# A change to a kernel

A Trainium2 kernel in Tile. Each change is traced through the code before it is run; then its result is given, and at the end why.

## The inputs

From the reference program:

~~~python
D_MODEL = 1024
BATCH = 1
SEQ = 512
DEPTH = 2
MEM_LEN = 256
GRID_W = 64
CHUNK = 128
Q_BLOCK = 128
EPS = 1e-6
GM_GROUPS = 4
GM_GROUP_DIM = 128
GM_WIDTH = GM_GROUPS * GM_GROUP_DIM
HEAD_DIM = 64
N_Q_HEADS = 8
N_KV_HEADS = 2
Q_PER_KV = N_Q_HEADS // N_KV_HEADS
ATT_WIDTH = N_Q_HEADS * HEAD_DIM
KV_WIDTH = N_KV_HEADS * HEAD_DIM
ROPE_THETA = 10000.0
MIX_WIDTH = GM_WIDTH + ATT_WIDTH
IN_WIDTH = 2 * GM_WIDTH + ATT_WIDTH + 2 * KV_WIDTH
SPLITS = (GM_WIDTH, 2 * GM_WIDTH, 2 * GM_WIDTH + ATT_WIDTH, 2 * GM_WIDTH + ATT_WIDTH + KV_WIDTH)
X_HEADS = 4
X_HEAD_DIM = D_MODEL // X_HEADS
N_EXPERTS = 16
EC_FACTOR = 2
EXPERT_FF = 1024
PLE_DIM = 256
N_EVEN = (DEPTH + 1) // 2
N_ODD = DEPTH // 2
RWKV_HEADS = 8
RWKV_HEAD_DIM = 64
RWKV_WIDTH = RWKV_HEADS * RWKV_HEAD_DIM
DECAY_RANK = 64
ICLR_RANK = 64
GATE_RANK = 128
RWKV_SHIFT_COLS = 3 * RWKV_WIDTH + DECAY_RANK + ICLR_RANK
RWKV_COLS = RWKV_SHIFT_COLS + GATE_RANK
RWKV_GN_EPS = 64e-5
HYENA_COLS = 3 * HYENA_WIDTH
def setup_inputs(seed=0):
    out = dict(first_inputs(seed))
    for name, value in second_inputs(seed + 1).items():
        if name != "x":
            out[name + "_2"] = value
    return out
def setup_inputs(seed=0):
    import zlib
    import numpy as np
    out = dict(_drawn_inputs(seed))
    spreads = {}
    factors = {'xattn_norm_g': 4.101,
     'mem_norm_g': 3.825,
     'rwkv_w_up_2': 2.758,
     'rwkv_a0_2': 6.008,
     'rwkv_ln_w_2': 8.0,
     'rwkv_ln_b_2': 8.0,
     'hy_f_freq_2': 2.73,
     'na_norm_2': 8.0,
     'na_q_g_2': 8.0,
     'na_k_g_2': 8.0,
     'na_rpb_2': 8.0,
     'ffn_norm_2': 4.071,
     'ffn_conv_b_2': 4.104,
     'ple_norm_2': 150.154}
    for name, (base, spread) in spreads.items():
        noise = np.random.default_rng([zlib.crc32(name.encode()), seed]).standard_normal(out[name].shape)
        drawn = base * np.exp(spread * noise) if base else spread * noise
        out[name] = jnp.asarray(drawn.astype(out[name].dtype))
    for name, factor in factors.items():
        out[name] = (out[name] * factor).astype(out[name].dtype)
    return out
~~~

## The kernel

This version passes the check below. Parts that the changes do not touch are left out, as marked.

~~~python
import math
from contextlib import ExitStack, contextmanager, nullcontext
import numpy as np
import concourse.bass as bass
import concourse.tile as tile
from concourse import mybir
from concourse.masks import make_identity
F32 = mybir.dt.float32
F32R = mybir.dt.float32r
I32 = mybir.dt.int32
AF = mybir.ActivationFunctionType
OP = mybir.AluOpType
AX = mybir.AxisListType
PSUM = bass.MemoryType.PSUM
P = 128
L = 512
D = 1024
KT = D // P
TT = L // P
EPS = 1e-6
W = 256
# ... lines 22 to 41 left out
def prepare(f):
# ... lines 43 to 72 left out
    mk = []
    for j in (0, 1, 3):
        c = 16 * j + cq
        cs = np.clip(c - 8, 0, 48)
        col = 16 * j - 8 + fr_
# ... lines 78 to 137 left out
class Kern:
    def __init__(self, tc, ctx, d):
# ... lines 140 to 143 left out
        self.dram = ctx.enter_context(tc.tile_pool(name="dram", bufs=1, space=bass.MemoryType.DRAM))
# ... lines 145 to 149 left out
        self.ident = self.const.tile([P, P], F32, name="ident")
# ... lines 151 to 155 left out
    def pool(self, name, bufs=1, side=None, **kw):
        return self.tc.tile_pool(name=name, bufs=bufs, side=side, reuse_waits="tile", **kw)
    @contextmanager
    def base(self, name, xsrc, slots=8):
# ... lines 160 to 196 left out
    def bank(self, tag):
        return self.ps.tile([P, 512], F32, name=tag, tag=tag, bufs=self.banks[tag])
# ... lines 199 to 206 left out
    def split(self, hi, lo, src, scale=None):
# ... lines 208 to 214 left out
    def weight(self, src, kt=KT, w=W):
        nc = self.nc
        n = -(-kt * w // 1024)
        hi = self.wsp.tile([P, kt, w], F32R, name="whi", tag="whi")
        lo = self.wsp.tile([P, kt, w], F32R, name="wlo", tag="wlo")
        for i in range(n):
            sl = slice(i * kt // n, (i + 1) * kt // n)
            raw = self.wraw.tile([P, kt // n, w], F32, name="wraw", tag="wraw")
# ... lines 223 to 229 left out
        nc.tensor.matmul(out, st[0], mv[0], start=first, stop=False)
        nc.tensor.matmul(out, st[0], mv[1], start=False, stop=False)
        self.last = nc.tensor.matmul(out, st[1], mv[0], start=False, stop=last).ins
    def x_split(self, g, src=None, kt=KT):
        src = self.xT if src is None else src
        hi = self.xs.tile([P, kt, L], F32R, name="xhi", tag="xhi", bufs=1)
        lo = self.xs.tile([P, kt, L], F32R, name="xlo", tag="xlo", bufs=1)
# ... lines 237 to 248 left out
        ps = self.sm()
# ... lines 250 to 264 left out
        self.perm, self.router, self.waiting, self.n_seen = perm, router, [], 0
# ... lines 266 to 283 left out
        nc, ps = self.nc, self.acc
# ... lines 285 to 295 left out
        self.waiting = []
# ... lines 297 to 329 left out
        ps = (bank or self.sm)()
# ... lines 331 to 340 left out
        ps = self.mm()[:, 0:n]
# ... lines 342 to 345 left out
    def linear_m(self, wsrc, tiles, x, evict, kt=KT):
# ... lines 347 to 358 left out
        ps = self.mm()
# ... lines 360 to 375 left out
    def mix(self, l):
        nc, tc, d = self.nc, self.tc, self.d
        with self.pool(f"mix{l}", 1) as pool, self.pool(f"mixt{l}", 2) as tp:
# ... lines 379 to 391 left out
            for i, s in ((0, 0.125), (1, 1.0)):
                A = pool.tile([P, TT, 32, 2], F32, name=f"ropeA{i}")
                B = pool.tile([P, TT, 32, 2], F32, name=f"ropeB{i}")
# ... lines 395 to 420 left out
            for h0, h1 in ((8, 10), (0, 8)):
# ... lines 422 to 429 left out
                A, B = tabs[0 if h0 == 0 else 1]
                for t in range(TT):
                    q = qk[:, t, h0:h1, :]
                    t1 = tp.tile([P, n, 64], F32, name="rt1", tag="ut", bufs=4)
# ... lines 434 to 459 left out
            def ev_u(m, ps):
                t1 = tp.tile([P, L], F32, name="ut", tag="ut", bufs=4)
# ... lines 462 to 472 left out
            for g in range(4):
# ... lines 474 to 477 left out
                t1 = tp.tile([P, TT, P], F32, name="gmt", tag="ut", bufs=4)
# ... lines 479 to 507 left out
            for b, src in ((0, uT), (1, atT)):
                _, bc = self.stats(src, 4, 512)
# ... lines 510 to 526 left out
        ps = self.tp()
# ... lines 528 to 534 left out
    def mem_kv(self, l, lean=False):
        nc, d = self.nc, self.d
        with self.pool(f"memw{l}", 2, side="right") as wsp, self.pool(f"memr{l}", 2 if lean else 4, side="right") as ring, \
                self.pool(f"mem{l}", side="right") as pool, self.pool(f"memt{l}", 2, side="right") as tp:
            env = dict(wsp=wsp, wraw=ring, **(self.aside() if lean else {}))
            with self.using(**env):
# ... lines 541 to 546 left out
                nxt = self.weight(d["xa_kv"][l, 0])
            yield
            kd = self.dram.tile([P, KT, 256], F32, name=f"kd{l}")
            vd = self.dram.tile([P, 2, D], F32, name=f"vd{l}")
# ... lines 551 to 558 left out
            for c in range(8):
                w = nxt
                for s in range(2):
                    with self.using(**env):
                        if s == 0 and c < 7:
                            nxt = self.weight(d["xa_kv"][l, c + 1])
# ... lines 565 to 572 left out
    def xattn(self, l):
        nc, tc, d = self.nc, self.tc, self.d
        with self.pool(f"xa{l}", 1) as pool, self.pool(f"xat{l}", 2) as tp:
# ... lines 576 to 586 left out
            def ev_q(m, ps):
                t1 = self.tmp.tile([P, L], F32, name="qt", tag="sq")
# ... lines 589 to 627 left out
    def moe(self, l, fill):
        nc, tc, d = self.nc, self.tc, self.d
        E, S = 16, 64
# ... lines 631 to 686 left out
                slot = rp.tile(shp, F32, name="slot")
# ... lines 688 to 802 left out
    def ffn(self, i):
        nc, tc, d = self.nc, self.tc, self.d
        with self.pool(f"ffn{i}", 1) as pool, self.pool(f"ffnt{i}", 2) as tp:
            x = self.x_split(f"ffn_g{i}")
            self.norms()
            def conv(m, ps, acc):
                us = tp.tile([P, L], F32, name="us", tag="us")
# ... lines 810 to 841 left out
    def ple(self, i):
        nc, tc, d = self.nc, self.tc, self.d
        with self.pool(f"ple{i}", 1) as pool, self.pool(f"plet{i}", 2) as tp:
# ... lines 845 to 856 left out
            def ev(m, ps):
                t1 = tp.tile([P, L], F32, name="pg", tag="pg")
# ... lines 859 to 869 left out
                self.add_x(m, t1)
# ... lines 871 to 874 left out
    def na(self):
        nc, tc, d = self.nc, self.tc, self.d
        with self.pool("na", 1) as pool:
            hi = self.xs.tile([P, KT, L], F32R, name="xhi", tag="xhi", bufs=1)
            lo = self.xs.tile([P, KT, L], F32R, name="xlo", tag="xlo", bufs=1)
            for k in range(KT):
                g = self.vec("na_g", k)
                src = self.by_col(self.xT[:, k, :])
                h = hi[:, k, :].rearrange("p (c r) -> p c r", r=8)
                nc.scalar.activation(h, src, AF.Copy, scale=g)
                nc.vector.scalar_tensor_tensor(lo[:, k, :].rearrange("p (c r) -> p c r", r=8), src, g, h.bitcast(F32),
# ... lines 886 to 889 left out
            def ev(c, t, ps):
# ... lines 891 to 894 left out
                else:
                    sl = slice((c - 8) * W, (c - 7) * W)
                    up = slice(0, 64) if t == 0 else slice(64, P)
# ... lines 898 to 910 left out
            with self.weights("na0"):
                self.linear_tm(d["na_w"], range(8), (hi, lo), ev)
                for i in range(2):
                    ss = pool.tile([P, TT, 16], F32, name=f"nass{i}")
                    rinv = pool.tile([P, TT, 16], F32, name=f"nari{i}")
                    for t in range(TT):
                        for hh in range(2):
                            sq = self.tmp.tile([P, 8, 64], F32, name="nasq", tag="sq")
                            nc.scalar.activation(sq, qk[i][:, t, hh * 8:hh * 8 + 8, :], AF.Square)
                            nc.vector.tensor_reduce(ss[:, t, hh * 8:hh * 8 + 8], sq, axis=AX.X, op=OP.add)
# ... lines 921 to 924 left out
                    for t in range(TT):
                        eng = nc.vector if t % 2 else nc.gpsimd
                        eng.tensor_tensor(qk[i][:, t], qk[i][:, t], rinv[:, t].unsqueeze(2).to_broadcast([P, 16, 64]), op=OP.mult)
                self.linear_tm(d["na_w"], range(8, 12), (hi, lo), ev)
            with self.pool("naa", 1) as ap, self.pool("nat", 2) as tp:
                kz = [[ap.tile([P, 2, L], F32R, name=f"nakz{b}{i}") for i in range(2)] for b in range(2)]
                for b in range(2):
                    for i in range(2):
                        for e in range(2):
                            half = slice(64, P) if e == 0 else slice(0, 64)
                            nc.gpsimd.memset(kz[b][i][half, e, :].bitcast(F32), 0.0)
                oh = self.xs.tile([P, KT, L], F32R, name="xhi", tag="xhi", bufs=1)
                ol = self.xs.tile([P, KT, L], F32R, name="xlo", tag="xlo", bufs=1)
                def prep(pr):
                    hs = slice(2 * pr, 2 * pr + 2)
                    ps = self.fl()
                    for t in range(TT):
                        nc.tensor.transpose(ps[:, t * P:(t + 1) * P], qk[1][:, t, hs, :].rearrange("p a c -> p (a c)"), self.ident)
                    kh, kl = kz[pr % 2]
                    for e in range(2):
                        r = slice(e * 64, e * 64 + 64)
                        self.split(kh[r, e, :], kl[r, e, :], ps[r, :], self.vec("na_kg", 0)[r])
                    ps = self.fl()
                    for t in range(TT):
                        nc.tensor.transpose(ps[:, t * P:(t + 1) * P], qk[0][:, t, hs, :].rearrange("p a c -> p (a c)"), self.ident)
# ... lines 950 to 953 left out
                nxt = prep(0)
                for pr in range(8):
                    hs = slice(2 * pr, 2 * pr + 2)
                    qh, ql, kh, kl = nxt
                    if pr < 7:
                        nxt = prep(pr + 1)
                    po = self.sm()
                    sums = tp.tile([P, TT, 2], F32, name="nasm", tag="nasm")
                    for j in range(TT):
# ... lines 963 to 965 left out
                        nc.tensor.matmul(s, sel, mask[:, (0, 1, 1, 2)[j], f0 * 8:f0 * 8 + n].unsqueeze(1).to_broadcast([16, 2, n]),
# ... lines 967 to 970 left out
                        nc.vector.tensor_tensor(pe, s, bias[:, hs, f0 * 8:f0 * 8 + n], op=OP.add)
                        nm = tp.tile([P, 2], F32, name="nanm", tag="nanm", bufs=4)
                        nc.vector.tensor_reduce(nm, pe, axis=AX.X, op=OP.max, negate=True)
# ... lines 974 to 979 left out
                        for ci, (a, b, _) in enumerate(pieces):
                            for e in range(2):
                                nc.tensor.transpose(tps[0:b - a, ci, e, :], pe[:, e, a:b], self.ident)
                        cp = nc.vector.tensor_copy if j == 1 else nc.scalar.copy
                        if n == 256:
                            cp(PT, tps)
                        else:
                            for ci, (a, b, _) in enumerate(pieces):
                                cp(PT[0:b - a, ci], tps[0:b - a, ci])
                        for e in range(2):
                            h = 2 * pr + e
                            for ci, (a, b, vi) in enumerate(pieces):
                                nc.tensor.matmul(po[:, j * P + e * 64:j * P + e * 64 + 64], PT[0:b - a, ci, e, :],
                                                 vs[0:b - a, vi, h * 64:h * 64 + 64], start=(ci == 0), stop=(ci == 1))
                    nc.vector.reciprocal(sums, sums)
                    o = tp.tile([P, TT, 2, 64], F32, name="nao", tag="nape", bufs=3)
                    nc.vector.tensor_tensor(o, po.rearrange("p (t e c) -> p t e c", t=TT, e=2),
                                            sums.unsqueeze(3).to_broadcast([P, TT, 2, 64]), op=OP.mult)
                    ps = self.sm()
                    for t in range(TT):
                        nc.tensor.transpose(ps[:, t * P:(t + 1) * P], o[:, t].rearrange("p e c -> p (e c)"), self.ident)
# ... lines 1001 to 1008 left out
    def mix2_begin(self, late, xd):
        nc = self.nc
        self.xs = late.enter_context(self.pool("xs0", side="right"))
# ... lines 1012 to 1014 left out
        self.rbc = self.xs.tile([P, L], F32, name="rbc")
        nc.scalar.copy(self.rbc, bc)
# ... lines 1017 to 1019 left out
    def mix2(self, x, late):
        nc, tc, d = self.nc, self.tc, self.d
        H = 64
        yd = self.dram.tile([2, 4, P, L], F32, name="yd")
        hd = self.dram.tile([8, P, L], F32, name="hd")
        ad = self.dram.tile([4, P, L], F32, name="ad")
        with self.pool("m2c") as pool, self.pool("m2r", 2) as self.wraw, \
                self.psum("m2", mm=2, ea=2, iv=2, st=1, py=1):
            hp = 0
            rw = Rwkv(self, pool, ad)
            zd = rw.zd = self.dram.tile([12, P, L], F32, name="zd")
            with self.pool("m2w", 2, side="right") as self.wsp, self.pool("m2h", 2, side="right") as tp:
# ... lines 1032 to 1038 stand in the diff
                    nc.scalar.activation(acc, us, AF.Identity, bias=self.vec("hb", j), scale=w[1])
                    nc.vector.scalar_tensor_tensor(acc[:, 1:L], us[:, 0:L - 1], w[0], acc[:, 1:L], op0=OP.mult, op1=OP.add)
                    nc.vector.scalar_tensor_tensor(acc[:, 0:L - 1], us[:, 1:L], w[2], acc[:, 0:L - 1], op0=OP.mult, op1=OP.add)
                    if j < 4:
                        nc.sync.dma_start(hd[j], acc)
                    elif j < 8:
                        s1[j - 4] = acc
                    else:
# ... lines 1047 to 1053 stand in the diff
                rw.begin()
                for _ in rw.elementwise(0):
                    pass
                rw.values(0)
                rw.products(0)
                rw.inverse(0)
# ... lines 1060 to 1101 stand in the diff
                        nc.tensor.transpose(ps[:, t * P:(t + 1) * P], sT[:, t * P:(t + 1) * P], self.ident)
# ... lines 1103 to 1109 stand in the diff
                        fh, fl = self.weight(d["four"][ft, part], TT, P)
                        for k in range(TT):
# ... lines 1112 to 1118 stand in the diff
                        nc.vector.tensor_copy(re[0:1, 1, :], t1[0:1, 1, :])
                        nc.vector.memset(t1[0:1, :, :], 0.0)
                    nc.vector.tensor_tensor(re[:, 0, :], re[:, 0, :], t1[:, 1, :], op=OP.subtract)
                    nc.vector.tensor_tensor(re[:, 1, :], re[:, 1, :], t1[:, 0, :], op=OP.add)
                    for part in range(2):
                        nc.sync.dma_start(yd[part, ft, :, cs], re[:, part, :])
    def mix2_end(self, hd, yd, ad):
        nc, d = self.nc, self.d
        with self.pool("m2o") as pool, self.weights("m2o"), self.pool("m2ot", 2) as tp:
            hi = pool.tile([P, KT, L], F32R, name="chi")
            lo = pool.tile([P, KT, L], F32R, name="clo")
            with self.pool("m2y") as yp:
                Yf = [yp.tile([P, 8, L], F32R, name=f"Yf{i}") for i in range(2)]
                for part in range(2):
                    for k in range(0, 4, 2):
                        raw = self.wraw.tile([P, 2, L], F32, name="yraw", tag="wraw")
                        nc.sync.dma_start(raw, yd[part, k:k + 2].rearrange("k p c -> p k c"))
                        sl = slice(4 * part + k, 4 * part + k + 2)
                        self.split(Yf[0][:, sl, :], Yf[1][:, sl, :], raw)
                g = [self.weight(d["ifour"][h]) for h in range(2)]
                for ct in range(4):
                    xs = tp.tile([P, 2, L], F32, name="xs2", tag="xs2")
                    nc.sync.dma_start(xs[:, 0], hd[ct])
                    nc.sync.dma_start(xs[:, 1], hd[4 + ct])
                    nc.scalar.activation(xs[:, 1], xs[:, 1], AF.Copy, scale=self.vec("hbias", ct))
                    sl = slice(ct * P, (ct + 1) * P)
                    ps = self.mm()
                    for h in range(2):
                        for k in range(KT):
                            self.mm3(ps[:, h * W:(h + 1) * W], (Yf[0][:, k, sl], Yf[1][:, k, sl]),
                                     (g[h][0][:, k, :], g[h][1][:, k, :]), k == 0, k == KT - 1)
                    nc.vector.scalar_tensor_tensor(xs[:, 1], ps, self.rn[:, ct:ct + 1], xs[:, 1], op0=OP.mult, op1=OP.add)
                    nc.vector.tensor_tensor(xs[:, 1], xs[:, 1], xs[:, 0], op=OP.mult)
                    if self.dbg:
                        nc.vector.tensor_copy(self.xT[:, 4 + ct, :], xs[:, 1])
                    self.split(hi[:, 4 + ct, :], lo[:, 4 + ct, :], xs[:, 1])
            for k in range(4):
# ... lines 1156 to 1159 left out
                self.split(hi[:, k, :], lo[:, k, :], a)
# ... lines 1161 to 1163 left out
            self.linear_fm(d["mx_o"], range(4), (hi, lo), self.add_x)
    def hyena_kernel(self):
# ... lines 1166 to 1168 left out
        with self.pool("hkw", 2, side="right") as wsp, self.pool("hkr", 2, side="right") as ring, \
                self.pool("hk", side="right") as pool, self.pool("hkt", 2, side="right") as tp:
            env = dict(wsp=wsp, wraw=ring, **self.aside())
# ... lines 1172 to 1196 left out
            hp = [pool.tile([P, TT, 512], F32R, name=f"hp{i}") for i in range(2)]
            hm = [pool.tile([P, TT, 512], F32R, name=f"hm{i}") for i in range(2)]
            acc = pool.tile([P, 512], F32, name="hsum")
            for t in range(TT):
                dec = ring.tile([P, 512], F32, name="dec", tag="wraw")
# ... lines 1202 to 1214 left out
                for pair, op in ((hp, OP.add), (hm, OP.subtract)):
# ... lines 1216 to 1219 left out
            with self.using(**env):
                nxt = self.weight(d["four"][0, 0], TT, P)
# ... lines 1222 to 1227 left out
            for ft in range(4):
                for part, ker in enumerate((hp, hm)):
                    fh, fl = nxt
                    with self.using(**env):
                        if (ft, part) != (3, 1):
                            nxt = self.weight(d["four"][ft + part, 1 - part], TT, P)
# ... lines 1234 to 1237 left out
                    nc.scalar.copy(o, ps)
                    if part == 1 and ft == 0:
                        ps = self.fl()
                        for k in range(TT):
                            self.mm3(ps[0:1, :], (fh[:, k, 0:1], fl[:, k, 0:1]), (hp[0][:, k, :], hp[1][:, k, :]), k == 0, k == TT - 1)
                        nc.scalar.copy(o[0:1, :], ps[0:1, :])
                    nc.scalar.dma_start(self.cd[:, part, ft, :], o)
                    yield
class Rwkv:
    def __init__(self, K, pool, ad):
        self.K, self.pool, self.ad = K, pool, ad
        nc, d = K.nc, K.d
        H = 64
        t = lambda name, shape, dt=F32: pool.tile([P] + shape, dt, name=name)
        self.amask = t("amask", [2, 192])
        nc.scalar.dma_start(self.amask, d["amask"])
        self.lmask = t("lmask", [2, H], I32)
        nc.scalar.dma_start(self.lmask, d["lmask"])
        self.rst = t("rst", [L])
        nc.scalar.dma_start(self.rst, d["rst"].partition_broadcast(P))
        self.bones = t("bones", [P])
        nc.scalar.dma_start(self.bones, d["bones"])
        self.hsel = pool.tile([2, P], F32, name="hsel")
        nc.scalar.dma_start(self.hsel, d["hsel"])
        self.I2 = t("I2", [H])
        for e in range(2):
            hs = slice(e * H, e * H + H)
            nc.vector.tensor_copy(self.I2[hs, :], K.ident[hs, hs])
        self.omu = t("omu", [26])
# ... lines 1267 to 1287 stand in the diff
        return self.K.bank("ea")
    def iv(self):
        return self.K.bank("iv")
    def st(self):
        return self.K.bank("st")
    def ev(self, m, ps):
        K, nc = self.K, self.K.nc
        if m == 13:
            nc.vector.tensor_tensor(self.gd, ps, K.rbc, op=OP.mult)
# ... lines 1297 to 1299 left out
        nc.vector.tensor_tensor(z, ps, K.rbc, op=OP.mult)
        self.z[m] = z
    def shifted(self, out, z, dr, col):
        K, nc = self.K, self.K.nc
        m = K.vec("mu", 13 * dr + col)
        nc.scalar.activation(out, z, AF.Copy, scale=self.omu[:, 13 * dr + col:13 * dr + col + 1])
# ... lines 1306 to 1308 left out
            nc.vector.scalar_tensor_tensor(out[:, 0:L - 1], z[:, 1:L], m, out[:, 0:L - 1], op0=OP.mult, op1=OP.add)
    def begin(self):
        nc = self.K.nc
        for dr in range(2):
            self.shifted(self.wad[dr], self.z[12], dr, 12)
            nc.scalar.activation(self.wad[dr][0:64, :], self.wad[dr][0:64, :], AF.Tanh)
    def elementwise(self, pr):
        K, nc, d = self.K, self.K.nc, self.K.d
        c0 = math.exp(-0.5)
# ... lines 1318 to 1325 stand in the diff
                self.z[m] = self.pool.tile([P, L], F32, name="z", tag="z", bufs=3)
                nc.sync.dma_start(self.z[m], self.zd[m])
        zk, zr, zv = self.z[4 + pr], self.z[pr], self.z[8 + pr]
        bon = self.bons[pr] = t_("bon", bufs=2)
        for dr in range(2):
            psw = self.ea()
            nc.tensor.matmul(psw, lora[0:H, dr, :], self.wad[dr][0:H, :], start=True, stop=True)
            psa = self.ea()
            nc.tensor.matmul(psa, lora[H:P, dr, :], self.wad[dr][H:P, :], start=True, stop=True)
# ... lines 1335 to 1337 left out
            kd, rd, vd = t_("kd"), t_("rd"), t_("vd", bufs=2)
            self.shifted(kd, zk, dr, 4 + pr)
            self.shifted(rd, zr, dr, pr)
            self.shifted(vd, zv, dr, 8 + pr)
            sq = t_("t1")
            nc.scalar.activation(sq, kd, AF.Square, scale=K.vec("k_k", pr))
            ps = self.ea()
# ... lines 1345 to 1349 left out
            ps = self.ea()
            for t in range(TT):
                nc.tensor.transpose(ps[0:2, t * P:(t + 1) * P], kn[:, 2 * t:2 * t + 2], K.ident)
            knT = self.pool.tile([2, L], F32, name="knT", tag="ce", bufs=1)
            nc.scalar.copy(knT, ps[0:2, :])
            ps = self.ea()
            nc.tensor.matmul(ps, self.hsel, knT, start=True, stop=True)
            kk = t_("kk")
            nc.vector.scalar_tensor_tensor(kk, kd, K.vec("k_k", pr), ps, op0=OP.mult, op1=OP.mult)
            ks = t_("t1")
            nc.scalar.activation(ks, a, AF.Identity, bias=self.oka[:, pr:pr + 1], scale=K.vec("k_a", pr))
            nc.vector.tensor_tensor(kd, kd, ks, op=OP.mult)
            ci, ce = t_("ci"), t_("ce")
            nc.vector.tensor_tensor_scan(ci, self.rst, sg, initial=0.0, op0=OP.mult, op1=OP.add)
            tot = self.tile("tot", [8], 2)
            nc.vector.tensor_copy(tot, ch(ci)[:, :, H - 1])
            nc.scalar.activation(PC[:, dr, :], tot, AF.Exp, scale=-c0)
            if dr == 0:
                nc.vector.tensor_tensor(ce, ci, sg, op=OP.subtract)
            else:
                nc.vector.tensor_tensor(ch(ce), tot.unsqueeze(2).to_broadcast([P, 8, H]), ch(ci), op=OP.subtract)
                nc.vector.tensor_tensor(ci, ce, sg, op=OP.add)
            pi = t_("t1")
            nc.scalar.activation(pi, ci, AF.Exp, scale=-c0)
            nc.scalar.activation(ce, ce, AF.Exp, scale=-c0)
            nc.scalar.activation(ci, ci, AF.Exp, scale=c0)
            yield
# ... lines 1377 to 1385 stand in the diff
            if dr == 0:
                nc.vector.tensor_tensor(bon, ps, vd, op=OP.mult)
            else:
                nc.vector.tensor_tensor(rd, ps, vd, op=OP.mult)
# ... lines 1390 to 1441 stand in the diff
        flat = lambda x: x.rearrange("u e b s t -> (u e b) (s t)")
        Dn, Dr, R, W = (self.tile(n, [256]) for n in ("Dn", "Dr", "R", "W"))
        sq = lambda x: x.rearrange("p (s t) -> p s t", s=16)
        nc.sync.dma_start(Dn[0:H], flat(sc)[0:H])
        nc.sync.dma_start(Dr[H:P], flat(sc)[H:P])
        nc.gpsimd.tensor_copy(sq(Dn[H:P]), Dr[H:P].rearrange("p (s t) -> p t s", s=16))
        nc.gpsimd.memset(R, 0.0)
        nc.gpsimd.memset(R[:, 0:256:17], 1.0)
        nv, rv = sq(Dn), sq(R)
        for s in range(15):
            n, w = s + 1, 15 - s
            o = W[:, 0:n * w].rearrange("p (r t) -> p r t", r=n)
            nc.gpsimd.tensor_tensor(o, rv[:, 0:n, s].unsqueeze(2).to_broadcast([P, n, w]),
                                    nv[:, s, n:16].unsqueeze(1).to_broadcast([P, n, w]), op=OP.mult)
# ... lines 1456 to 1460 left out
        XQ = self.tile("XQ", [2, 8, H])
        X = XQ
        Q = self.tile("Q", [2, 8, H])
        nc.gpsimd.memset(M, 0.0)
        Mf = M.rearrange("p d c t -> p (d c) t")
        for e in range(2):
            for b in range(4):
                r0 = e * H + b * 16
                nc.sync.dma_start(Mf[r0:r0 + 16, :, b * 16:b * 16 + 16], sm[:, e, b].rearrange("u s t -> s u t"))
        f2 = lambda T: T.rearrange("p d c t -> p (d c t)")
        nc.vector.transpose(f2(X), f2(M))
        def prod(dr, lhs, rhs):
            ps = self.iv()
# ... lines 1474 to 1485 stand in the diff
        Q2 = self.tile("Q", [2, 8, B])
        for dr in range(2):
            i, o = (0, B) if dr == 0 else (B, 0)
            for c in range(8):
# ... lines 1490 to 1496 stand in the diff
            for e in range(2):
                rs = slice(e * H + o, e * H + o + B)
                nc.scalar.copy(Q2[rs, dr], ps[rs, dr * 256:dr * 256 + 256].rearrange("p (c t) -> p c t", t=B))
        ps = self.iv()
        for dr in range(2):
            i, o = (B, 0) if dr == 0 else (0, B)
            for c in range(8):
                for e in range(2):
                    r = e * H
                    nc.tensor.matmul(ps[r + o:r + o + B, (dr * 8 + c) * B:(dr * 8 + c + 1) * B],
                                     Q2[r + i:r + i + B, dr, c, :], M[r + i:r + i + B, dr, c, i:i + B],
                                     start=True, stop=True, tile_position=(r + i, r + o))
        for dr in range(2):
            i, o = (B, 0) if dr == 0 else (0, B)
# ... lines 1511 to 1581 stand in the diff
        Y = self.Y
        mean, var = self.tile("ymean", [8], 2), self.tile("yvar", [8], 2)
        nc.vector.tensor_reduce(mean, Y, axis=AX.X, op=OP.add)
        nc.vector.tensor_scalar(mean, mean, 1.0 / H, None, op0=OP.mult)
        nc.vector.tensor_tensor(Y, Y, mean.unsqueeze(2).to_broadcast([P, 8, H]), op=OP.subtract)
        sq = self.tile("ysq")
        nc.scalar.activation(sq, Y.rearrange("p c v -> p (c v)"), AF.Square)
        nc.vector.tensor_reduce(var, sq.rearrange("p (c v) -> p c v", v=H), axis=AX.X, op=OP.add)
        nc.vector.tensor_scalar(var, var, 1.0 / H, 64e-5, op0=OP.mult, op1=OP.add)
        nc.gpsimd.tensor_tensor(var, var, K.mhalf, op=OP.pow)
        nc.vector.tensor_tensor(Y, Y, var.unsqueeze(2).to_broadcast([P, 8, H]), op=OP.mult)
        ps = self.st()
        for c in range(8):
            for e in range(2):
                hs = slice(e * H, e * H + H)
                nc.tensor.matmul(ps[hs, c * H:(c + 1) * H], Y[hs, c, :], self.I2[hs, :], start=True, stop=True)
        o = self.tile("ysq")
        nc.scalar.activation(o, ps, AF.Identity, bias=K.vec("ln_b", pr), scale=K.vec("ln_w", pr))
        nc.vector.tensor_tensor(o, o, self.bons[pr], op=OP.add)
        gup = self.tile("gup", [P])
        nc.sync.dma_start(gup, K.d["g_up"][:, pr * P:(pr + 1) * P])
        ps = self.st()
        nc.tensor.matmul(ps, gup, self.gd, start=True, stop=True)
        nc.vector.tensor_tensor(o, o, ps, op=OP.mult)
        nc.sync.dma_start(self.ad[pr], o)
def body(tc, stop=None, start=None, **d):
    with ExitStack() as ctx:
        K = Kern(tc, ctx, d)
# ... lines 1610 to 1612 left out
        done = [start is None]
        K.dbg = stop == 'dbg'
        def run(name, fn):
# ... lines 1616 to 1620 left out
            return done[0] is None
# ... lines 1622 to 1624 left out
        def first():
            K.kv = {}
            for _ in K.mem_kv(0):
                pass
# ... lines 1629 to 1663 left out
def kernel(**inputs):
    import concourse.bacc as bacc
    from concourse.bass_utils import run_bass_kernel_spmd
    arrays = prepare({k: np.asarray(v) for k, v in inputs.items()})
# ... lines 1668 to 1675 left out
~~~

## The check

Each version is built for the chip and then run in the instruction-level simulator with its race detector on. The run must end, and the outputs must be finite and agree with the reference within bounds. A version can fail by a data race, a semaphore race, a deadlock, NaN or inf, wrong values, a read of memory that it has not written, or a refusal by the build. The simulator fills memory that was never written with NaN and refuses most reads of bytes that still belong to an earlier tile. Tile gives a tile its slot at its first write; tiles of one tag take their slots in the order in which the code first writes them, while other ready work may be reordered; a deadlock over slots is found when the kernel is built. The race detector takes semaphore waits and drains, with what follows from them, as order. Queue order serves between TensorE's matmuls and transposes, except in the row-tile case below; on another engine it does not order a compute instruction's write after an earlier compute instruction's read, whatever the distance. It also counts as data races, when nothing orders them, two engines on one PSUM bank and 32-partition quadrant, reads included; two matmuls from different row tiles of one tiling mode into one bank and quadrant; and two Pool instructions in which different Q7 cores both read or both write the same 16 partitions, the cores being counted from each operand's start partition. A wait on an engine's compute instruction covers its earlier compute instructions. Most reads of SBUF or PSUM bytes last written under another tensor's name are refused, padding included.

## Change 1, to the kernel above

~~~diff
--- before.py
+++ after.py
@@ -1032,7 +1032,7 @@
                 s1 = {}
                 def ev(m, ps):
                     j = m - 14
-                    us = tp.tile([P, L], F32, name="us", tag="us")
+                    us = tp.tile([P, L], F32, name="us", tag="us", bufs=1)
                     nc.vector.tensor_tensor(us, ps, self.rbc, op=OP.mult)
                     w = [self.vec("hw", 12 * i + j) for i in range(3)]
                     acc = tp.tile([P, L], F32, name="hva", tag="hva")
@@ -1047,7 +1047,7 @@
                         nc.vector.tensor_tensor(acc, s1[j - 8], acc, op=OP.mult)
                         nc.sync.dma_start(hd[j - 4], acc)
                 def ev_z(m, ps):
-                    us = tp.tile([P, L], F32, name="us", tag="us")
+                    us = tp.tile([P, L], F32, name="us", tag="us", bufs=1)
                     nc.vector.tensor_tensor(us, ps, self.rbc, op=OP.mult)
                     nc.sync.dma_start(zd[m], us)
                 self.linear_m(d["mx_w"], (12, 13, 4, 0, 8), x, rw.ev)
@@ -1060,42 +1060,46 @@
                 self.linear_m(d["mx_w"], (5, 1, 9), x, ev_z)
                 for _ in rw.elementwise(1):
                     pass
+                rw.prepare(0)
+                rw.chain(0)
                 rw.values(1)
-                with tc.high_priority(offset=hp):
-                    rw.chain(0)
                 rw.finish(0)
+                rw.products(1)
                 self.linear_m(d["mx_w"], (6, 2, 10, 7, 3, 11), x, ev_z)
+                rw.inverse(1)
+                for _ in rw.elementwise(2):
+                    pass
                 self.linear_m(d["mx_w"], [m for j in range(4) for m in (18 + j, 22 + j, 14 + j)], x, ev)
-                nxt = rw.elementwise(2)
-                next(nxt)
             late.close()
             with self.pool("m2b", side="right") as pb:
                 rw.sets.append(rw.room(pb))
-                for pr in range(1, 4):
-                    rw.products(pr)
-                    if pr < 3:
-                        for _ in nxt:
-                            pass
-                    rw.inverse(pr)
-                    with tc.high_priority(offset=hp):
-                        rw.chain(pr)
-                    if pr < 3:
-                        rw.values(pr + 1)
-                    rw.finish(pr)
-                    if pr < 2:
-                        nxt = rw.elementwise(pr + 2)
-                        next(nxt)
-                self.hyena_fourier(hd, yd)
+                rw.products(2)
+                for _ in rw.elementwise(3):
+                    pass
+                rw.prepare(1)
+                rw.chain(1)
+                rw.values(2)
+                rw.finish(1)
+                rw.inverse(2)
+                rw.products(3)
+                rw.prepare(2)
+                rw.chain(2)
+                rw.values(3)
+                rw.finish(2)
+                rw.inverse(3)
+                rw.prepare(3)
+                rw.chain(3)
+                rw.finish(3)
+                self.hyena_fourier(hd, yd, pool)
         return hd, yd, ad
-    def hyena_fourier(self, hd, yd):
+    def hyena_fourier(self, hd, yd, rp):
         nc, d = self.nc, self.d
-        with self.pool("hyf", side="right") as pool, self.pool("hyt", 2, side="right") as tp, \
-                self.pool("hyw", 1, side="right") as self.wsp:
+        with self.pool("hyf", side="right") as pool, self.pool("hyw", 1, side="right") as self.wsp:
             for hc in range(2):
                 st = [pool.tile([P, TT, W], F32R, name=f"st{i}", tag=f"st{i}") for i in range(2)]
                 cs = slice(hc * W, hc * W + W)
                 for ct in range(2):
-                    sT = tp.tile([P, L], F32, name="sT", tag="sT", bufs=1)
+                    sT = self.wraw.tile([P, L], F32, name="sT", tag="wraw")
                     nc.sync.dma_start(sT, hd[4 + 2 * hc + ct])
                     ps = self.mm()
                     for t in range(TT):
@@ -1103,7 +1107,7 @@
                     src = ps.rearrange("p (t c) -> p t c", t=TT)
                     self.split(st[0][:, :, ct * P:(ct + 1) * P], st[1][:, :, ct * P:(ct + 1) * P], src)
                 for ft in range(4):
-                    CD = tp.tile([P, 2, W], F32, name="CD", tag="CD")
+                    CD = self.wraw.tile([P, 2, W], F32, name="CD", tag="wraw")
                     nc.sync.dma_start(CD, self.cd[:, :, ft, cs])
                     pp = self.mm()
                     for part in range(2):
@@ -1112,7 +1116,7 @@
                             self.mm3(pp[:, part * W:part * W + W], (fh[:, k, :], fl[:, k, :]), (st[0][:, k, :], st[1][:, k, :]),
                                      k == 0, k == TT - 1)
                     A, B = (pp[:, part * W:part * W + W].unsqueeze(1).to_broadcast([P, 2, W]) for part in range(2))
-                    re, t1 = (tp.tile([P, 2, W], F32, name=n, tag=n, bufs=b) for n, b in (("fre", 2), ("ft1", 1)))
+                    re, t1 = (rp.tile([P, 2, W], F32, name=n, tag="z", bufs=3) for n in ("fre", "ft1"))
                     nc.vector.tensor_tensor(re, A, CD, op=OP.mult)
                     nc.vector.tensor_tensor(t1, B, CD, op=OP.mult)
                     if ft == 0:
@@ -1267,21 +1271,23 @@
         nc.vector.tensor_scalar(self.omu, K.vec("mu"), -1.0, 1.0, op0=OP.mult, op1=OP.add)
         self.oka = t("oka", [4])
         nc.vector.tensor_scalar(self.oka, K.vec("k_a"), -1.0, 1.0, op0=OP.mult, op1=OP.add)
-        self.AR = t("AR", [2, 8, 128])
+        self.AR = t("AR", [2, 8, 192])
         self.BK = t("BK", [2, 8, 128])
-        self.SVs = [t(f"SV{i}", [2, 8, 2, H]) for i in range(2)]
+        self.SV = t("SV", [2, 8, 2, H])
+        self.S = t("S", [2, 8, H])
         self.sets = [self.room(pool)]
         self.Y = t("Y", [8, H])
         self.gd = t("gd", [L])
         self.wad = [t(f"wad{i}", [L]) for i in range(2)]
         self.z = {}
-        self.PCs, self.bons, self.vds = {}, {}, {}
+        self.bons, self.vds = {}, {}
     def room(self, pool):
         n = len(self.sets) if hasattr(self, "sets") else 0
         t = lambda name, shape: pool.tile([P] + shape, F32, name=f"{name}{n}")
-        return (t("GS", [2, 2, 8, 192]),
-                t("BT", [2, 8, 128]),
-                t("M", [2, 8, 64]))
+        return (t("AB", [2, 2, 8, 192]),
+                t("M", [2, 8, 64]),
+                t("AG", [2, 8, 128]),
+                t("HF", [2, 8, 128]))
     def tile(self, name, shape=None, bufs=1):
         return self.pool.tile([P] + (shape or [L]), F32, name=name, tag=name, bufs=bufs)
     def ea(self):
@@ -1318,8 +1324,8 @@
         H = 64
         ch = lambda ap: ap.rearrange("p (c t) -> p c t", t=H)
         t_ = self.tile
-        PC = self.PCs[pr] = self.tile("PC", [2, 8], 2)
-        lora = self.tile("lora", [2, P], 2)
+        PC = self.tile("PC", [2, 8])
+        lora = self.tile("lora", [2, P])
         nc.sync.dma_start(lora, d["lora"][:, :, pr * P:(pr + 1) * P])
         for m in (4 + pr, pr, 8 + pr):
             if m not in self.z:
@@ -1377,9 +1383,14 @@
             AR, BK = self.AR[:, dr], self.BK[:, dr]
             nc.vector.tensor_tensor(AR[:, :, 0:H], ch(ce), ch(kk), op=OP.mult)
             nc.vector.tensor_tensor(AR[:, :, H:P], ch(rd), ch(pi), op=OP.mult)
+            nc.gpsimd.tensor_tensor(AR[:, :, P:], self.I2.unsqueeze(1).to_broadcast([P, 8, H]),
+                                    PC[:, dr, :].unsqueeze(2).to_broadcast([P, 8, H]), op=OP.mult)
             nc.vector.scalar_tensor_tensor(kk, kk, -1.0, a, op0=OP.mult, op1=OP.mult)
-            nc.vector.tensor_tensor(BK[:, :, 0:H], ch(kk), ch(ci), op=OP.mult)
-            nc.vector.tensor_tensor(BK[:, :, H:P], ch(kd), ch(ci), op=OP.mult)
+            for e in range(2):
+                hs = slice(e * H, e * H + H)
+                b, k = slice(e * H, e * H + H), slice((1 - e) * H, (1 - e) * H + H)
+                nc.vector.tensor_tensor(BK[hs, :, b], ch(kk)[hs], ch(ci)[hs], op=OP.mult)
+                nc.vector.tensor_tensor(BK[hs, :, k], ch(kd)[hs], ch(ci)[hs], op=OP.mult)
             nc.vector.scalar_tensor_tensor(rd, rd, K.vec("r_k", pr), kd, op0=OP.mult, op1=OP.mult)
             ps = self.ea()
             nc.tensor.matmul(ps, self.bones, rd, start=True, stop=True)
@@ -1390,52 +1401,46 @@
                 nc.vector.tensor_tensor(bon, bon, rd, op=OP.add)
             self.vds[pr, dr] = vd
             yield
+    es = [(e, slice(e * 64, e * 64 + 64), slice((1 - e) * 64, (1 - e) * 64 + 64)) for e in range(2)]
     def values(self, pr):
-        K, nc = self.K, self.K.nc
-        H = 64
-        SV = self.SVs[pr % 2]
+        nc = self.K.nc
         for dr in range(2):
             vd = self.vds[pr, dr]
             ps = self.ea()
-            for t in range(TT):
-                nc.tensor.transpose(ps[:, t * P:(t + 1) * P], vd[:, t * P:(t + 1) * P], K.ident)
-            pv = ps.rearrange("p (t e c) -> p t e c", t=TT, e=2)
-            SVc = SV[:, dr].rearrange("p (t two) e c -> p t two e c", two=2)
-            for par in range(2):
-                for e in range(2):
-                    nc.scalar.copy(SVc[(1 - e) * H:(1 - e) * H + H, :, par, e, :], pv[par * H:par * H + H, :, e, :])
+            for c in range(8):
+                cs = slice(c * 64, c * 64 + 64)
+                for e, hs, os in self.es:
+                    nc.tensor.matmul(ps[os, cs], vd[hs, cs], self.I2[hs], start=True, stop=True)
+            for e, hs, os in self.es:
+                nc.scalar.copy(self.SV[os, dr, :, e, :], ps[os].rearrange("p (c v) -> p c v", c=8))
     def products(self, pr):
         K, nc = self.K, self.K.nc
-        G, B, _ = self.sets[pr % 2]
+        AB, _, AG, HF = self.sets[int(pr == 2)]
         H = 64
-        for e in range(2):
-            hs = slice(e * H, e * H + H)
-            nc.gpsimd.tensor_copy(G[hs, e, :, :, 128:192].rearrange("p d c t -> p (d c) t"),
-                                  self.I2[hs].unsqueeze(1).to_broadcast([H, 16, H]))
         for dr in range(2):
-            for e in range(2):
-                hs, os = slice(e * H, e * H + H), slice((1 - e) * H, (1 - e) * H + H)
-                GS, BT = G[:, e, dr], B[:, dr]
-                nc.scalar.copy(GS[hs, :, 0:128], self.AR[hs, dr])
-                for c2 in range(0, 8, 2):
+            for c2 in range(0, 8, 2):
+                cs = slice(c2, c2 + 2)
+                for e, hs, os in self.es:
                     ps = self.ea()
                     for cc in range(2):
-                        nc.tensor.matmul(ps[:, cc * 192:(cc + 1) * 192], self.BK[hs, dr, c2 + cc, :], GS[hs, c2 + cc, :],
+                        nc.tensor.matmul(ps[:, cc * 192:(cc + 1) * 192], self.BK[hs, dr, c2 + cc, :], self.AR[hs, dr, c2 + cc, :],
                                          start=True, stop=True)
-                    ps = ps[:, 0:384].rearrange("p (c x) -> p c x", c=2)
-                    mk = self.amask[:, dr, :].unsqueeze(1).to_broadcast([P, 2, 192])
-                    cs = slice(c2, c2 + 2)
-                    nc.vector.tensor_tensor(BT[hs, cs], ps[0:H, :, 0:128], mk[0:H, :, 0:128], op=OP.mult)
-                    nc.vector.tensor_tensor(GS[os, cs], ps[H:P], mk[H:P], op=OP.mult)
-                    nc.scalar.copy(GS[hs, cs, 128:192], ps[0:H, :, 128:192])
+                    nc.vector.tensor_tensor(AB[:, e, dr, cs], ps[:, 0:384].rearrange("p (c x) -> p c x", c=2),
+                                            self.amask[:, dr, :].unsqueeze(1).to_broadcast([P, 2, 192]), op=OP.mult)
+            ps = self.ea()
+            for c in range(8):
+                for e, hs, os in self.es:
+                    nc.tensor.matmul(ps[hs, c * H:(c + 1) * H], self.AR[hs, dr, c, 0:H], self.I2[hs], start=True, stop=True)
+            nc.scalar.copy(AG[:, dr, :, 0:H], ps.rearrange("p (c k) -> p c k", c=8))
+            nc.scalar.copy(HF[:, dr], self.AR[:, dr, :, H:])
     def inverse(self, pr):
         K, nc = self.K, self.K.nc
         H = 64
         sc = K.dram.tile([16, 2, 4, 16, 16], F32, name=f"sc{pr}")
         sm = K.dram.tile([16, 2, 4, 16, 16], F32, name=f"sm{pr}")
-        _, BT, M = self.sets[pr % 2]
-        N = BT.rearrange("p d c x -> p (d c) x")
+        AB, M, _, _ = self.sets[int(pr == 2)]
         for e in range(2):
+            N = AB[:, e].rearrange("p d c x -> p (d c) x")
             for b in range(4):
                 r0 = e * H + b * 16
                 nc.sync.dma_start(sc[:, e, b].rearrange("u s t -> s u t"), N[r0:r0 + 16, :, b * 16:b * 16 + 16])
@@ -1474,12 +1479,12 @@
             for c in range(8):
                 for e in range(2):
                     hs = slice(e * H, e * H + H)
-                    nc.tensor.matmul(ps[hs, c * H:(c + 1) * H], lhs[hs, dr, c, 0:H], rhs[hs, dr, c, 0:H], start=True, stop=True)
+                    nc.tensor.matmul(ps[hs, c * H:(c + 1) * H], lhs(e)[hs, dr, c, 0:H], rhs[hs, dr, c, 0:H], start=True, stop=True)
             return ps.rearrange("p (c t) -> p c t", t=H)
         for dr in range(2):
-            nc.scalar.copy(Q[:, dr], prod(dr, BT, X))
+            nc.scalar.copy(Q[:, dr], prod(dr, lambda e: AB[:, e], X))
         for dr in range(2):
-            nc.vector.copy_predicated(M[:, dr], self.lmask[:, dr, :].unsqueeze(1).to_broadcast([P, 8, H]), prod(dr, Q, M))
+            nc.vector.copy_predicated(M[:, dr], self.lmask[:, dr, :].unsqueeze(1).to_broadcast([P, 8, H]), prod(dr, lambda e: Q, M))
         nc.vector.transpose(f2(X), f2(M))
         B = 32
         ps = self.iv()
@@ -1490,7 +1495,7 @@
                 for e in range(2):
                     r = e * H
                     nc.tensor.matmul(ps[r + o:r + o + B, (dr * 8 + c) * B:(dr * 8 + c + 1) * B],
-                                     BT[r + i:r + i + B, dr, c, o:o + B], X[r + i:r + i + B, dr, c, i:i + B],
+                                     AB[r + i:r + i + B, e, dr, c, o:o + B], X[r + i:r + i + B, dr, c, i:i + B],
                                      start=True, stop=True, tile_position=(r + i, r + o))
         for dr in range(2):
             o = B if dr == 0 else 0
@@ -1511,71 +1516,69 @@
             for e in range(2):
                 rs = slice(e * H + o, e * H + o + B)
                 nc.scalar.copy(M[rs, dr, :, i:i + B], ps[rs, dr * 256:dr * 256 + 256].rearrange("p (c t) -> p c t", t=B))
+    def prepare(self, pr):
+        K, nc = self.K, self.K.nc
+        AB, M, AG, HF = self.sets[int(pr == 2)]
+        SV, H = self.SV, 64
+        v8 = lambda ps: ps.rearrange("p (c x) -> p c x", c=8)
+        v4 = lambda ps: ps.rearrange("p (c x) -> p c x", c=4)
+        for dr in range(2):
+            ps = self.iv()
+            for c in range(8):
+                for e, hs, os in self.es:
+                    nc.tensor.matmul(ps[hs, c * H:(c + 1) * H], AB[os, e, dr, c, 0:H], SV[os, dr, c, e, :], start=True, stop=True)
+            nc.scalar.copy(AG[:, dr, :, H:], v8(ps))
+        for dr in range(2):
+            for c4 in range(0, 8, 4):
+                cs = slice(c4, c4 + 4)
+                ps = self.iv()
+                for c in range(4):
+                    for e, hs, os in self.es:
+                        nc.tensor.matmul(ps[hs, c * P:(c + 1) * P], M[hs, dr, c4 + c, :], AG[hs, dr, c4 + c, :], start=True, stop=True)
+                nc.vector.tensor_copy(AG[:, dr, cs, 0:H], v4(ps)[:, :, 0:H])
+                for e, hs, os in self.es:
+                    nc.scalar.copy(SV[hs, dr, cs, e, :], v4(ps)[hs, :, H:])
+        for dr in range(2):
+            for c4 in range(0, 8, 4):
+                cs = slice(c4, c4 + 4)
+                ps = self.iv()
+                for c in range(4):
+                    for e, hs, os in self.es:
+                        nc.tensor.matmul(ps[hs, c * P:(c + 1) * P], AG[hs, dr, c4 + c, 0:H], AB[hs, e, dr, c4 + c, H:], start=True, stop=True)
+                nc.vector.tensor_tensor(HF[:, dr, cs], HF[:, dr, cs], v4(ps), op=OP.add)
     def chain(self, pr):
         K, nc = self.K, self.K.nc
         H = 64
-        es = [(e, slice(e * H, e * H + H)) for e in range(2)]
-        def pick(t, c, swap=False):
-            a, b = t[:, 0, c], t[:, 1, 7 - c]
-            if swap:
-                a, b = b, a
-            step = b.offset - a.offset
-            assert step > 0
-            return bass.AP(a.tensor, a.offset, [a.ap[0], [step, 2]] + list(a.ap[1:]))
-        SV, Y, PC = self.SVs[pr % 2], self.Y, self.PCs[pr]
-        GS, BT, M = self.sets[pr % 2]
-        for e, hs in es:
+        AB, _, _, HF = self.sets[int(pr == 2)]
+        S, SV = self.S, self.SV
+        for st in range(7):
+            ps = self.st()
             for dr in range(2):
-                nc.gpsimd.memset(SV[hs, dr, 7 * dr, e, :], 0.0)
-        ST = None
-        for st in range(8):
-            c_of = (st, 7 - st)
-            col = (lambda dr: dr * H) if st < 4 else (lambda dr: (1 - dr) * H)
-            two = lambda ap: ap.rearrange("p (d v) -> p d v", d=2)
-            bank = self.st()
-            px, pu, pss = (bank[:, i * P:(i + 1) * P] for i in range(3))
-            py = K.bank("py")
-            for dr in range(2):
-                for e, hs in es:
-                    nc.tensor.matmul(px[hs, dr * H:dr * H + H], GS[:, e, dr, c_of[dr], 0:H], SV[:, dr, c_of[dr], e, :],
-                                     start=True, stop=True)
-            for dr in range(2):
-                for e, hs in es:
-                    nc.tensor.matmul(py[hs, col(dr):col(dr) + H], GS[:, e, dr, c_of[dr], H:P], SV[:, dr, c_of[dr], e, :],
-                                     start=(dr == 0), stop=False, skip_group_check=True)
-            xs = self.tile("xc", [2, H], 2)
-            nc.vector.tensor_copy(xs, two(px[:, 0:P]))
-            for dr in range(2):
-                for e, hs in es:
-                    nc.tensor.matmul(pu[hs, dr * H:dr * H + H], M[hs, dr, c_of[dr], :], xs[hs, dr, :], start=True, stop=True)
-            for e, hs in es:
-                nc.vector.tensor_copy(pick(SV[hs, :, :, e, :], st), two(pu[hs, 0:P]))
-            if st < 7:
+                c = (st, 7 - st)[dr]
+                for e, hs, os in self.es:
+                    nc.tensor.matmul(ps[hs, dr * H:dr * H + H], AB[:, e, dr, c, P:], SV[:, dr, c, e, :], start=(dr == 0),
+                                     stop=(st == 0 and dr == 1), skip_group_check=True)
+            if st:
                 for dr in range(2):
-                    for e, hs in es:
-                        nc.tensor.matmul(pss[hs, dr * H:dr * H + H], GS[:, e, dr, c_of[dr], 128:192], SV[:, dr, c_of[dr], e, :],
-                                         start=True, stop=True)
-                new = self.tile("ST", [2, H], 2)
-                pc = pick(PC, st).unsqueeze(2).to_broadcast([P, 2, H])
-                if ST is None:
-                    nc.vector.tensor_tensor(new, two(pss[:, 0:P]), pc, op=OP.mult)
-                else:
-                    nc.vector.tensor_tensor(new, two(pss[:, 0:P]), ST, op=OP.add)
-                    nc.vector.tensor_tensor(new, new, pc, op=OP.mult)
-                ST = new
-                for e, hs in es:
-                    nc.scalar.copy(pick(SV[hs, :, :, e, :], st + 1), new[hs])
-            for dr in range(2):
-                for e, hs in es:
-                    nc.tensor.matmul(py[hs, col(dr):col(dr) + H], BT[hs, dr, c_of[dr], H:P], SV[hs, dr, c_of[dr], e, :],
-                                     start=False, stop=(dr == 1), skip_group_check=True)
-            lo, hi = min(c_of), max(c_of)
-            a, b = Y[:, lo], Y[:, hi]
-            yv = bass.AP(a.tensor, a.offset, [a.ap[0], [b.offset - a.offset, 2]] + list(a.ap[1:]))
-            if st < 4:
-                nc.scalar.copy(yv, two(py[:, 0:P]))
-            else:
-                nc.vector.tensor_tensor(yv, yv, two(py[:, 0:P]), op=OP.add)
+                    c = (st, 7 - st)[dr]
+                    for e, hs, os in self.es:
+                        nc.tensor.matmul(ps[hs, dr * H:dr * H + H], HF[hs, dr, c, H:], S[hs, dr, c, :], start=False,
+                                         stop=(dr == 1), skip_group_check=True)
+            a, b = S[:, 0, st + 1], S[:, 1, 6 - st]
+            new = bass.AP(a.tensor, a.offset, [a.ap[0], [b.offset - a.offset, 2]] + list(a.ap[1:]))
+            nc.vector.tensor_copy(new, ps[:, 0:P].rearrange("p (d v) -> p d v", d=2))
+        ps = self.iv()
+        for dr in range(2):
+            for c in range(8):
+                for e, hs, os in self.es:
+                    nc.tensor.matmul(ps[hs, c * H:(c + 1) * H], AB[:, e, dr, c, H:P], SV[:, dr, c, e, :],
+                                     start=(dr == 0 and c == 0), stop=False, skip_group_check=True)
+        for dr in range(2):
+            for c in (range(1, 8) if dr == 0 else range(6, -1, -1)):
+                for e, hs, os in self.es:
+                    nc.tensor.matmul(ps[hs, c * H:(c + 1) * H], HF[hs, dr, c, 0:H], S[hs, dr, c, :], start=False,
+                                     stop=(dr == 1 and c == 0), skip_group_check=True)
+        nc.scalar.copy(self.Y, ps.rearrange("p (c v) -> p c v", c=8))
     def finish(self, pr):
         K, nc = self.K, self.K.nc
         H = 64
~~~

### Trace

1. Hunks, in order.
- `ev` and `ev_z`: tag "us" goes to bufs=1.
- Call order: `prepare`, `chain`, `values`, `finish`, `products`, `inverse` and `elementwise` are rearranged for the four `pr` values. `elementwise(3)` now stands before `values(2)`.
- `hyena_fourier`: sT and CD move to tag "wraw" (2 slots). fre and ft1 move to tag "z" (3 slots) of pool m2c.
- `Rwkv.__init__`: AR widens to 192, there is one SV, and S is new. `room` gives AB, M, AG, HF. PC and lora drop to one buffer.
- `elementwise`: Pool writes AR[:, :, P:], and BK is laid out per half.
- `values`, `products`, `inverse`, `chain` are rewritten, `prepare` is new. They use banks ea (2), iv (2) and st (1).

2. "us" with one slot. `us` is written, read by three operations or one DMA, then released. The next `us` waits for that release, and no earlier `us` is needed by a later tile's write. One slot only serialises.

3. hyena tags. Does CD in "wraw" starve the weight loads? CD takes one of two slots and stays until `re` and `t1` are formed. `weight(d["four"]..., TT, P)` has n = ceil(512/1024) = 1 raw tile. Raw 0 takes the free slot and is released after its split, and raw 1 takes that same slot, since slots come from the free pool. The next CD then waits only for earlier work. fre and ft1 hold 512 fp32 each, equal to a z tile, and three slots cover two live tiles plus one being stored. It closes.

4. Set and operand lifetimes. `int(pr == 2)` puts pr 0, 1 and 3 in set 0 and pr 2 in set 1.
- `products(1)` follows `chain(0)`. `products(2)` follows `rw.sets.append`. `products(3)` follows `chain(1)`.
- AR and BK: `elementwise(2)` comes after `products(1)`, `elementwise(3)` after `products(2)`, and `products(3)` before anything else writes them.
- SV: `values(n+1)` always follows `chain(n)`.

No data is lost by name.

5. PSUM legality of the new matmuls. In `chain`, `start=(dr == 0)` clears the bank's bits on the 64 partitions of each e. The dr = 1 columns then find clear bits and overwrite, which the Trainium skill's PSUM page describes as the sound idiom for groups sharing a bank. The HF matmul of the same columns then adds. The Y group opens at dr = 0, c = 0 only, so c = 1..7 overwrite and later passes add. In `prepare`, row half os (in the first product; row half hs in the other two) writes output half hs, so the two row tiles of one mode write different quadrants. S reads: dr 0 uses c 1..7, written by `S[:, 0, st + 1]` for st 0..6. dr 1 uses c 6..0, written by `S[:, 1, 6 - st]`. Every slice read is written first.

6. Operands. The Pool product into AR reads I2 and PC, both in SBUF. `AB` is written by VectorE from one PSUM input and one SBUF mask. The `es` list uses only literals in the class body, so it evaluates there.

7. Space. `room` grows from 24+8+4 to 24+4+8+8 KiB. AR gains 4, S adds 4, and one SV of 8 leaves, against small savings in lora, us, xc and ST. The total needs unseen pools and cannot be formed.

8. Rotating tags under the new order. The unchanged lines are `bon = self.bons[pr] = t_("bon", bufs=2)` and `t_("vd", bufs=2)`, one vd per dr. Each `pr` therefore takes both vd slots until `values(pr)` has read them.
- pr 0: `elementwise(0)` then `values(0)`. Both slots are released.
- pr 1: `elementwise(1)`, then `values(1)`. Released.
- pr 2: `elementwise(2)` writes vds[2,0] and vds[2,1]. Next in code come `products(2)` and `elementwise(3)`; `values(2)` only comes after `chain(1)`.

So the first write of vds[3,0] in `self.shifted(vd, zv, dr, 8 + pr)` needs vds[2,0] released, and that release includes the reads in `values(2)`.

9. Can the scheduler move `values(2)` ahead of the blocked write? `values(2)` writes into `ps = self.ea()`, and tiles of tag "ea" are first written in code order. All ea tiles of `elementwise(3)` therefore precede it. For dr = 0 those are psw, psa, the squared-norm tile, the transposes, the hsel product and the bones product with rd. The last one is read by `nc.vector.tensor_tensor(bon, ps, vd, op=OP.mult)`, which needs vds[3,0]. It holds one ea bank. Suppose dr = 1 runs ahead with the other bank: its last tile is read by `nc.vector.tensor_tensor(rd, ps, vd, op=OP.mult)` and needs vds[3,1], so it holds the second bank. Both ea banks are then held, and the ea tile of `values(2)` has none.

The circle: vds[3,0] waits for `values(2)`; `values(2)` waits for an ea bank; that bank waits for the bon product; the bon product waits for vds[3,0]. No reordering breaks it, because the tag order is fixed.

10. Does "bon" add to it? bon(1) is read in `finish(1)`, and bon(2) is live too, so bon(3) waits for `finish(1)`. That path needs prepare, chain and finish of pr 1, which use iv and st and no ea tile, so by itself it might be reordered free. It does not matter beside step 9.

11. Did the old order avoid this? It finished `values(pr + 1)` before `next(nxt)` began `elementwise(pr + 2)`, so vd slots were free. The same two slots sufficed there, and the new order moves the reader after the next writer.

12. Weighing. The vd/ea cycle follows from printed lines and holds on every schedule; it is met when the kernel is built. The space question stays open and is the main alternative. The forecast is a deadlock over slots, starting at vds[3,0] in `elementwise(3)`.

Verdict before the run: it deadlocks (chance of passing: 5 in 100).

### Result

The version deadlocked.

~~~text
DeadlockException: Deadlock detected!
Tile vd_15082 (needed by I-15087, InstActivation from kernel.py::1311) is waiting for a slot of tag 'vd' (without tag= or offset=, a tile's tag is its name) of pool 'm2c' (bufs=2); all of that tag's slots are held by vd_14374, vd_14438.
Tile ea_15454 (needed by I-15455, InstMatmult from kernel.py::1413) is waiting for a slot of tag 'ea' (without tag= or offset=, a tile's tag is its name) of pool 'psm2' (bufs=2); all of that tag's slots are held by ea_15133, ea_15198.
Tile gup_16667 (needed by I-16668, InstDMACopy from kernel.py::1605) is waiting for a slot of tag 'gup' (without tag= or offset=, a tile's tag is its name) of pool 'm2c' (bufs=1); all of that tag's slots are held by gup_16165.
If the tiles on a line above must be live at the same time, raise bufs= for their tag or give some of them another tag.
  line 1675, in kernel: with tile.TileContext(nc) as tc:
~~~

## Trying a fix

Steps 8 and 9 found it: vd_14374 and vd_14438 await `values(2)`, whose ea_15454 is blocked behind ea_15133 and ea_15198; vd_15082 belongs to `elementwise(3)`. Waiting gup_16667 is downstream. Moving `elementwise(3)` behind `values(2)` and `finish(1)` frees vd and bon without more space.

~~~diff
--- before.py
+++ after.py
@@ -1075,10 +1075,10 @@
                 rw.sets.append(rw.room(pb))
                 rw.products(2)
-                for _ in rw.elementwise(3):
-                    pass
                 rw.prepare(1)
                 rw.chain(1)
                 rw.values(2)
                 rw.finish(1)
+                for _ in rw.elementwise(3):
+                    pass
                 rw.inverse(2)
                 rw.products(3)
~~~

Both vd slots are now read by `values(2)` before `elementwise(3)` writes either, and bon(1) is read by `finish(1)` before bon(3). The ea order then has no circle. AR and BK are still rewritten after `products(2)` and before `products(3)`. No bytes are added. The remaining risks are the unseen space total and the mask columns 128 to 191 for the b rows, which the old code left unmasked; they weigh less than the closed fault. Chance of passing: 82 in 100.

The patched version passed the check.

The run confirms that the moved call breaks the circle for the check; the patched version was not run on a chip. The patch cures the fault. It gives up one part of the change, `elementwise(3)` ahead of `prepare(1)` and `chain(1)`, and keeps the rest. Four slots for "vd" would need 4 KiB more per partition, which the pools open here do not leave of the about 208 KiB; no run tested that, nor whether the move behind `finish(1)` is needed as well.

## Why change 1 failed

The deciding rule comes from the check's terms: tiles of one tag are first written in code order, and a slot is free only after the last use of its tile. A reader that stands behind the next writer therefore cannot overtake it when every slot of the tag that its own tile needs is held by earlier tiles whose use waits for that writer, as both "ea" banks are here. In the original kernel, `rw.values(pr + 1)` stood before `nxt = rw.elementwise(pr + 2)`, so two slots sufficed.

On a chip. The build stops while the instructions are being ordered, so no program exists and nothing reaches a chip.

The trace in hindsight. The forecast was right: steps 8 and 9 hold, and they decide the case. The space question of step 7, which step 12 left open, is settled by the patched version, which keeps the same tiles and sizes. That pass also settles the "wraw" and "z" tags of step 3, the set lifetimes of step 4 and the PSUM groups of step 5 as far as the check goes. Step 10 remained a possibility; the message lists no wait for a "bon" slot. Step 7 rested on pools that are not printed.

To carry over. When calls are reordered around a tag with fixed slots, list for each tile its last reader and check whether it stands before the first write that needs the tile's slot. If the reader comes later, check whether all the slots that its own tile could take, here the PSUM banks of "ea", can be held by work waiting for that write.
